# A change to a kernel

A Trainium2 kernel in Tile. Each change is traced through the code before it is run; then its result is given, and at the end why.

## The inputs

From the reference program:

~~~python
D_MODEL = 1024
BATCH = 1
SEQ = 512
DEPTH = 2
N_MIXERS = 2
N_GLA = (DEPTH + 1) // 2
N_MLA = DEPTH // 2
EPS = 1e-6
GLA_HEADS = 4
GLA_DK = D_MODEL // 2 // GLA_HEADS
GLA_DV = D_MODEL // GLA_HEADS
GLA_GATE_RANK = 16
GLA_TAU = 16.0
GLA_CHUNK = 64
MLA_HEADS = 8
MLA_NOPE = 128
MLA_ROPE = 64
MLA_VDIM = 128
MLA_Q_RANK = 384
MLA_KV_RANK = 256
ROPE_THETA = 10000.0
Q_BLOCK = 128
D_FF = -(-8 * D_MODEL // (3 * 256)) * 256
kernel_name = "hybrid_gla_mla_adaln_trunk"
_drawn_inputs = setup_inputs
def setup_inputs(seed: int = 0) -> dict:
    key = jax.random.key(seed)
    ks = jax.random.split(key, 24)
    D = D_MODEL
    f32 = jnp.float32
    def w(k, shape, fan_in):
        return jax.random.normal(k, shape, f32) * (fan_in ** -0.5)
    def gain(k, shape):
        return 1.0 + 0.02 * jax.random.normal(k, shape, f32)
    x = jax.random.normal(ks[0], (BATCH, SEQ, D), f32)
    c = jax.random.normal(ks[1], (BATCH, D), f32)
    offsets = jax.random.randint(ks[2], (BATCH, 1), 0, 4096, dtype=jnp.int32)
    positions = offsets + jnp.arange(SEQ, dtype=jnp.int32)[None, :]
    gla_in = 2 * GLA_HEADS * GLA_DK + 2 * GLA_HEADS * GLA_DV + GLA_GATE_RANK
    mla_in = MLA_Q_RANK + MLA_KV_RANK + MLA_ROPE
    return {
        "x": x,
        "c": c,
        "positions": positions,
        "ada_w": w(ks[3], (DEPTH, D, 6 * D), D),
        "ada_b": 0.02 * jax.random.normal(ks[4], (DEPTH, 6 * D), f32),
        "norm_mix": gain(ks[5], (DEPTH, D)),
        "norm_ffn": gain(ks[6], (DEPTH, D)),
        "gla_w_in": w(ks[7], (N_GLA, D, gla_in), D),
        "gla_w_gate": w(ks[8], (N_GLA, GLA_GATE_RANK, GLA_HEADS * GLA_DK), GLA_GATE_RANK),
        "gla_b_gate": 0.1 * jax.random.normal(ks[9], (N_GLA, GLA_HEADS * GLA_DK), f32),
        "gla_g_out": gain(ks[10], (N_GLA, GLA_DV)),
        "gla_w_out": w(ks[11], (N_GLA, GLA_HEADS * GLA_DV, D), GLA_HEADS * GLA_DV),
        "mla_w_in": w(ks[12], (N_MLA, D, mla_in), D),
        "mla_g_q": gain(ks[13], (N_MLA, MLA_Q_RANK)),
        "mla_w_q_up": w(ks[14], (N_MLA, MLA_Q_RANK, MLA_HEADS * (MLA_NOPE + MLA_ROPE)), MLA_Q_RANK),
        "mla_g_kv": gain(ks[15], (N_MLA, MLA_KV_RANK)),
        "mla_w_kv_up": w(ks[16], (N_MLA, MLA_KV_RANK, MLA_HEADS * (MLA_NOPE + MLA_VDIM)), MLA_KV_RANK),
        "mla_w_out": w(ks[17], (N_MLA, MLA_HEADS * MLA_VDIM, D), MLA_HEADS * MLA_VDIM),
        "ffn_w_in": w(ks[18], (DEPTH, D, 2 * D_FF), D),
        "ffn_w_out": w(ks[19], (DEPTH, D_FF, D), D_FF),
        "final_norm": gain(ks[20], (D,)),
    }
def setup_inputs(seed=0):
    import zlib
    import numpy as np
    out = dict(_drawn_inputs(seed))
    spreads = {}
    factors = {'norm_mix': 3.167,
     'norm_ffn': 3.002,
     'gla_g_out': 5.271,
     'mla_g_q': 8.0,
     'mla_g_kv': 8.0,
     'final_norm': 2.957}
    for name, (base, spread) in spreads.items():
        noise = np.random.default_rng([zlib.crc32(name.encode()), seed]).standard_normal(out[name].shape)
        drawn = base * np.exp(spread * noise) if base else spread * noise
        out[name] = __import__('jax').numpy.asarray(drawn.astype(out[name].dtype))
    for name, factor in factors.items():
        out[name] = (out[name] * factor).astype(out[name].dtype)
    return out
~~~

## The kernel

This version passes the check below. Parts that the changes do not touch are left out, as marked.

~~~python
from contextlib import ExitStack
import numpy as np
import concourse.bass as bass
import concourse.tile as tile
from concourse import mybir
from concourse._compat import with_exitstack
F32 = mybir.dt.float32
F32R = mybir.dt.float32r
BF16 = mybir.dt.bfloat16
I32 = mybir.dt.int32
AF = mybir.ActivationFunctionType
ALU = mybir.AluOpType
AX = mybir.AxisListType
PSUM = bass.MemoryType.PSUM
P = 128
D = 1024
S = 512
KD = D // P
NT = S // P
EPS = 1e-6
H = 4
DK = 128
DV = 256
RANK = 16
TAU = 16.0
MH = 8
NOPE = 128
ROPE = 64
VD = 128
QR = 384
KVR = 256
DFF = 2816
NFF = DFF // P
FF_CHUNKS = ((0, 8), (8, 15), (15, 22))
LEVELS = (1, 2, 4, 8, 16, 32, 64)
C_ADAB = 0
C_NMIX = 96
C_NFFN = 112
C_FIN = 128
C_GOUT = 136
C_BG = 138
C_GQ = 142
C_GKV = 145
C_FREQ = 147
NC_COL = 148
K_ID = 0
K_CAUS = 128
NK_COL = 256
MAGIC = 12582912.0
TWO_PI = 6.283185307179586476925286766559
# ... lines 51 to 63 left out
def trunk(ctx: ExitStack, tc: tile.TileContext, t: dict, out: bass.AP):
    nc = tc.nc
    cst = ctx.enter_context(tc.tile_pool(name="cst", bufs=1))
    wp = ctx.enter_context(tc.tile_pool(name="wp", bufs=3))
    ap_ = ctx.enter_context(tc.tile_pool(name="ada", bufs=2))
    ring = ctx.enter_context(tc.tile_pool(name="ring", bufs=1))
    sm = ctx.enter_context(tc.tile_pool(name="sm", bufs=4))
    att = ctx.enter_context(tc.tile_pool(name="att", bufs=2))
    psm = ctx.enter_context(tc.tile_pool(name="psm", bufs=4, space=PSUM))
    psa = ctx.enter_context(tc.tile_pool(name="psa", bufs=4, space=PSUM))
    NRING = 54
    def R(name, dt=F32, cols=S):
        return ring.tile([P, cols], dt, tag="ring", name=name, bufs=NRING)
    def bank(name):
        return psm.tile([P, S], F32, tag="mm", name=name)
    def abank(name):
        return psa.tile([P, S], F32, tag="aux", name=name)
    cols = cst.tile([P, NC_COL], F32, name="cols")
    kc = cst.tile([P, NK_COL], F32, name="kc")
    lm = cst.tile([P, 7 * 64], I32, name="lm")
    cact = cst.tile([P, D], F32, name="cact")
    x = [cst.tile([P, S], F32, name=f"x{k}") for k in range(KD)]
    ident = kc[:, K_ID:K_ID + P]
    ones = cst.tile([P, 1], F32, name="ones")
    nc.vector.memset(ones, 1.0)
    identr = cst.tile([P, P], F32R, name="identr")
    causr = cst.tile([P, P], F32R, name="causr")
    nc.scalar.dma_start(out=cact, in_=t["c"].to_broadcast([P, D]))
    nc.scalar.dma_start(out=cols, in_=t["cols"])
    nc.scalar.dma_start(out=kc, in_=t["kc"])
    nc.scalar.dma_start(out=lm, in_=t["lm"])
    for k in range(KD):
        nc.sync.dma_start(out=x[k], in_=t["x"][k])
    nc.scalar.activation(out=cact, in_=cact, func=AF.Silu)
    nc.vector.tensor_copy(out=identr, in_=ident)
    nc.vector.tensor_copy(out=causr, in_=kc[:, K_CAUS:K_CAUS + P])
    mod = [[cst.tile([P, KD], F32, name=f"mod{l}_{g}") for g in range(6)] for l in range(2)]
    def ada(l, g, k):
        n = g * KD + k
        w = ap_.tile([P, D], F32, tag="adaw", name="adaw")
        nc.sync.dma_start(out=w, in_=t["ada"][l * 48 + n])
        junk = ap_.tile([P, D], BF16, tag="junk", name="junk", bufs=1)
        m = mod[l][g][:, k:k + 1]
        acc = sm.tile([P, 1], F32, tag="adac", name="adac")
        nc.vector.scalar_tensor_tensor(out=junk, in0=w, scalar=1.0, in1=cact,
                                       op0=ALU.mult, op1=ALU.mult, accum_out=acc)
        nc.vector.tensor_tensor(out=m, in0=acc, in1=cols[:, C_ADAB + l * 48 + n:C_ADAB + l * 48 + n + 1],
                                op=ALU.add)
    gs_t = [[cst.tile([P, KD], F32, name=f"gs{l}_{j}") for j in range(2)] for l in range(2)]
    def gain(l, j, k):
        base = (C_NMIX if j == 0 else C_NFFN) + l * KD + k
        nc.vector.scalar_tensor_tensor(out=gs_t[l][j][:, k:k + 1], in0=mod[l][1 + 3 * j][:, k:k + 1],
                                       scalar=1.0, in1=cols[:, base:base + 1],
                                       op0=ALU.add, op1=ALU.mult)
    last = {}
    def wunit(src, n=1024, home=None):
        raw = wp.tile([P, 1024], F32, tag="raw", name="raw")
        nc.sync.dma_start(out=raw[:, :n], in_=src)
        if home is None:
            wh = wp.tile([P, 1024], F32R, tag="wh", name="wh")
            wl = wp.tile([P, 1024], F32R, tag="wl", name="wl")
        else:
            wh, wl = home
        nc.scalar.copy(out=wh[:, :n], in_=raw[:, :n])
        ins = nc.vector.tensor_tensor(out=wl[:, :n], in0=raw[:, :n], in1=wh[:, :n].bitcast(F32), op=ALU.subtract)
        last["w"] = ins.ins
        return wh, wl
    def mm3(ps, a, b, start, stop):
        (ah, al), (bh, bl) = a, b
        nc.tensor.matmul(ps, lhsT=ah, rhs=bh, start=start, stop=False)
        nc.tensor.matmul(ps, lhsT=ah, rhs=bl, start=False, stop=False)
        nc.tensor.matmul(ps, lhsT=al, rhs=bh, start=False, stop=stop)
    def sl(pair, *idx):
        return pair[0][idx], pair[1][idx]
    FULL = slice(0, S)
    HALVES = (slice(0, S // 2), slice(S // 2, S))
    def proj(ps, w, rhs, wk0=0, c=FULL):
        n = len(rhs)
        for k in range(n):
            wc = slice((wk0 + k) * P, (wk0 + k + 1) * P)
            mm3(ps[:, c], sl(w, slice(None), wc), sl(rhs[k], slice(None), c), k == 0, k == n - 1)
    def split(src, name, hi_scale=None):
        hi = R(name + "h", F32R)
        lo = R(name + "l", F32R)
        nc.scalar.copy(out=hi, in_=src)
        nc.vector.tensor_tensor(out=lo, in0=src, in1=hi.bitcast(F32), op=ALU.subtract)
        return hi, lo
    def rsqrt_small(y, v, n):
        y0 = sm.tile([P, n], I32, tag="rs_y", name="rs_y")
# ... lines 153 to 155 left out
        for it in range(3):
            a = sm.tile([P, n], F32, tag="rs_a", name="rs_a")
            b = sm.tile([P, n], F32, tag="rs_b", name="rs_b")
            nc.vector.tensor_tensor(out=a, in0=cur, in1=cur, op=ALU.mult)
            nc.vector.scalar_tensor_tensor(out=b, in0=a, scalar=-0.5, in1=v, op0=ALU.mult, op1=ALU.mult)
            o = y if it == 2 else sm.tile([P, n], F32, tag="rs_o", name="rs_o")
# ... lines 162 to 164 left out
    def rstd_stats(acc, width, name, c=FULL):
        n = (c.stop - c.start) // P
        with tc.high_priority():
            st = abank(name + "_st")
            for i in range(n):
                nc.tensor.matmul(st[:, i:i + 1], lhsT=acc[:, c.start + i * P:c.start + (i + 1) * P], rhs=ones,
                                 start=(i == 0), stop=(i == n - 1))
            v = sm.tile([P, n], F32, tag="rs_v", name="rs_v")
            nc.vector.tensor_scalar(out=v, in0=st[:, :n], scalar1=1.0 / width, scalar2=EPS,
                                    op0=ALU.mult, op1=ALU.add)
            y = sm.tile([P, n], F32, tag="rs_f", name="rs_f")
            rsqrt_small(y, v, n)
        return y
    def rstd_spread(y, r, name, c=FULL):
        n = (c.stop - c.start) // P
        with tc.high_priority():
            bc = abank(name + "_bc")
            for i in range(n):
                nc.tensor.matmul(bc[:, i * P:(i + 1) * P], lhsT=y[:, i:i + 1].to_broadcast([P, P]), rhs=ident,
                                 start=(i == 0), stop=(i == n - 1))
            nc.scalar.copy(out=r[:, c], in_=bc[:, :n * P])
    def rstd_bcast(acc, width, name):
        r = R(name + "_r")
        rstd_spread(rstd_stats(acc, width, name), r, name)
        return r
    class SumSq:
        def __init__(self):
            self.acc = R("acc")
            self.begun = set()
        def add(self, src, c=FULL):
            if all(i in self.begun for i in range(c.start, c.stop, P)):
                sq = R("sq")
                nc.scalar.activation(out=sq[:, c], in_=src, func=AF.Square)
                nc.vector.tensor_tensor(out=self.acc[:, c], in0=self.acc[:, c], in1=sq[:, c], op=ALU.add)
            else:
                nc.scalar.activation(out=self.acc[:, c], in_=src, func=AF.Square)
                self.begun |= set(range(c.start, c.stop, P))
    def modulated(hk, k, l, j, rstd, c=FULL):
        hi, lo = hk
        u = R("u")
        nc.vector.scalar_tensor_tensor(out=u[:, c], in0=x[k][:, c], scalar=gs_t[l][j][:, k:k + 1], in1=rstd[:, c],
                                       op0=ALU.mult, op1=ALU.mult)
        sh = mod[l][3 * j][:, k:k + 1]
        nc.scalar.activation(out=hi[:, c], in_=u[:, c], func=AF.Identity, bias=sh)
        nc.vector.scalar_tensor_tensor(out=lo[:, c], in0=u[:, c], scalar=sh, in1=hi[:, c].bitcast(F32),
                                       op0=ALU.add, op1=ALU.subtract)
    def h_tiles():
        return [(R("hh", F32R), R("hl", F32R)) for _ in range(KD)]
    def residual(ps, k, l, j, ss, c=FULL):
        ins = nc.vector.scalar_tensor_tensor(out=x[k][:, c], in0=ps[:, c], scalar=mod[l][2 + 3 * j][:, k:k + 1],
                                             in1=x[k][:, c], op0=ALU.mult, op1=ALU.add)
        if ss is not None:
            ss.add(x[k][:, c], c)
        return ins
    def att_tiles():
        return (att.tile([P, 1664], F32R, tag="ah", name="ah"), att.tile([P, 1664], F32R, tag="al", name="al"))
    def att_split(dst, view, src, pview=lambda a: a):
        hi, lo = view(dst[0]), view(dst[1])
        nc.scalar.copy(out=hi, in_=pview(src))
        nc.vector.tensor_tensor(out=lo, in0=pview(src), in1=hi.bitcast(F32), op=ALU.subtract)
    NH = 3
    def out_proj(src, rhs, l, j, nk=KD):
        for n in range(KD):
            w = wunit(src[n], nk * P)
            ps = bank("op")
            proj(ps, w, rhs)
            residual(ps, n, l, j, None)
    def boundary(src, rhs, l, j, nk, name, also=None, grp=None, gl_=None, gj=None, take=None):
        ss = SumSq()
        A, B = HALVES
        nf = KD - NH
        for n in range(nf):
            w = wunit(src[n], nk * P)
            ps = bank("op")
            proj(ps, w, rhs)
            ins = residual(ps, n, l, j, ss)
            if also is not None:
                with tc.issue_after(ins.ins):
                    also(n)
                    if n >= 2:
                        also(n + 3)
        gw = []
        if grp is not None:
            gw = [wunit(grp[u], home=att_tiles()) for u in range(2)]
        ws = [wunit(src[n], nk * P) for n in range(nf, KD)]
        rstd = R("rstd")
        h = h_tiles() if grp is not None else None
        def half(n, c, cut_=None):
            ps = bank("op") if c is A else abank("op")
            for k in range(nk):
                wc = slice(k * P, (k + 1) * P)
                mm3(ps[:, c], sl(ws[n - nf], slice(None), wc), sl(rhs[k], slice(None), c), k == 0, k == nk - 1)
                if cut_ is not None and k == 2:
                    cut_()
# ... lines 259 to 266 left out
        with tc.manual_schedule(engines={mybir.EngineType.PE}):
# ... lines 268 to 277 left out
            with tc.issue_after(last["rs"]):
# ... lines 279 to 282 left out
                group(A, pa, range(2, 6))
                rstd_spread(yb, rstd, name, B)
                group(A, pa, range(6, 8))
                pb = [abank("fg") for _ in range(4)]
                group(B, pb, range(0, 8))
            take(A, pa)
            take(B, pb)
        return h
    ss = SumSq()
    for k in range(KD):
        ss.add(x[k])
    rstd = rstd_bcast(ss.acc, D, "n0")
    h = h_tiles()
    pko = [bank(f"ko{i}") for i in range(4)] + [abank(f"ko{i}") for i in range(4, 8)]
    for k in range(KD):
        with tc.issue_after(last["rs"]):
            ada(0, 1, k)
            ada(0, 0, k)
            gain(0, 0, k)
            w = wunit(t["gla_ko"][k])
        modulated(h[k], k, 0, 0, rstd)
        for i in range(8):
            mm3(pko[i], sl(w, slice(None), slice(i * P, (i + 1) * P)), h[k], k == 0, k == KD - 1)
    wg = R("wg")
    nc.sync.dma_start(out=wg[:RANK], in_=t["wg"])
    wgh, wgl = R("wgh", F32R), R("wgl", F32R)
    nc.scalar.copy(out=wgh[:RANK], in_=wg[:RANK])
    nc.vector.tensor_tensor(out=wgl[:RANK], in0=wg[:RANK], in1=wgh[:RANK].bitcast(F32), op=ALU.subtract)
    gh, gl = R("glrh", F32R), R("glrl", F32R)
    nc.scalar.copy(out=gh[:RANK], in_=pko[0][:RANK])
    nc.vector.tensor_tensor(out=gl[:RANK], in0=pko[0][:RANK], in1=gh[:RANK].bitcast(F32), op=ALU.subtract)
    qk = {}
    def take(nm, hd, ps):
        r = R(nm)
        if nm == "q":
            nc.scalar.mul(r, ps, DK ** -0.5)
        else:
            nc.scalar.copy(out=r, in_=ps)
        qk[(nm, hd)] = r
    heads = {}
    def log_gate(hd):
        ps = abank("gate")
        c = slice(hd * DK, (hd + 1) * DK)
        mm3(ps, (wgh[:RANK, c], wgl[:RANK, c]), (gh[:RANK], gl[:RANK]), True, True)
        b = cols[:, C_BG + hd:C_BG + hd + 1]
        a = R("lga")
        nc.scalar.activation(out=a, in_=ps, func=AF.Abs, bias=b)
        nc.scalar.activation(out=a, in_=a, func=AF.Exp, scale=-1.0)
        nc.scalar.activation(out=a, in_=a, func=AF.Ln, bias=1.0)
        la = R("la")
        nc.vector.tensor_scalar(out=la, in0=ps, scalar1=b, scalar2=0.0, op0=ALU.add, op1=ALU.min)
        nc.vector.tensor_tensor(out=la, in0=la, in1=a, op=ALU.subtract)
        e1 = R("e1")
        nc.scalar.activation(out=e1, in_=la, func=AF.Exp, scale=1.0 / TAU)
        tt = R("tt")
        off, prev, n = 0, la, S
        offs = {}
        while n > 2:
            n //= 2
            pv = prev.rearrange("p (a b) -> p a b", b=2)
            nc.vector.tensor_tensor(out=tt[:, off:off + n], in0=pv[:, :, 0], in1=pv[:, :, 1], op=ALU.add)
            offs[S // n] = off
            prev = tt[:, off:off + n]
            off += n
        et = R("et")
        nc.scalar.activation(out=et[:, :off], in_=tt[:, :off], func=AF.Exp, scale=1.0 / TAU)
        heads[hd] = dict(e1=e1, et=et, offs=offs)
    def head_setup(hd):
        d = heads[hd]
        qs, kr = qk[("q", hd)], qk[("k", hd)]
        dg = R("dg")
        ps = abank("lv0")
        for i in range(NT):
            c = slice(i * P, (i + 1) * P)
            nc.tensor.matmul(ps[:, c], lhsT=kr[:, c], rhs=qs[:, c], start=(i == 0), stop=(i == NT - 1))
        nc.vector.tensor_tensor(out=dg.rearrange("p (a b) -> p a b", b=P),
                                in0=ps.rearrange("p (a b) -> p a b", b=P),
                                in1=ident[:, None, :].to_broadcast([P, NT, P]), op=ALU.mult)
        qf = R("qf")
        nc.vector.tensor_tensor(out=qf, in0=qs, in1=d["e1"], op=ALU.mult)
        d.update(kr=kr, qf=qf, dg=dg)
    def level(hd, li, s):
        d = heads[hd]
        kr, qf, dg = d["kr"], d["qf"], d["dg"]
        ps = abank("lv")
        for i in range(NT):
            c = slice(i * P, (i + 1) * P)
            nc.tensor.matmul(ps[:, i * 64:(i + 1) * 64], lhsT=kr[:, c],
                             rhs=qf[:, c].rearrange("p (a b s) -> p a b s", b=2, s=s)[:, :, 1, :],
                             start=(i == 0), stop=(i == NT - 1))
        na = 64 // s
        o = dg.rearrange("p (t a b s) -> p t a b s", t=NT, b=2, s=s)[:, :, :, 1, :]
        mk = lm[:, li * 64:(li + 1) * 64]
        dd = ps[:, :256]
        if 1 < s < 64:
            mk = mk.rearrange("p (a s) -> p a s", s=s)[:, None, :, :].to_broadcast([P, NT, na, s])
            dd = dd.rearrange("p (t a s) -> p t a s", t=NT, s=s)
        else:
            o = o.rearrange("p t a s -> p t (a s)")
            mk = mk[:, None, :].to_broadcast([P, NT, 64])
            dd = dd.rearrange("p (t a) -> p t a", t=NT)
        nc.vector.copy_predicated(out=o, mask=mk, data=dd)
    def decay(hd, s):
        d = heads[hd]
        e = d["e1"] if s == 1 else d["et"][:, d["offs"][s]:d["offs"][s] + S // s]
        na = S // (2 * s)
        ev = e.rearrange("p (a b) -> p a b", b=2)
        qv = d["qf"].rearrange("p (a b s) -> p a b s", b=2, s=s)[:, :, 1, :]
        kv = d["kr"].rearrange("p (a b s) -> p a b s", b=2, s=s)[:, :, 0, :]
        nc.vector.tensor_tensor(out=qv, in0=qv, in1=ev[:, :, 0:1].to_broadcast([P, na, s]), op=ALU.mult)
        nc.vector.tensor_tensor(out=kv, in0=kv, in1=ev[:, :, 1:2].to_broadcast([P, na, s]), op=ALU.mult)
    def scores(hd):
        d = heads[hd]
        kr, qf = d["kr"], d["qf"]
        pa = abank("od_a")
        pb = abank("od_b")
        c = [slice(i * P, (i + 1) * P) for i in range(NT)]
        nc.tensor.matmul(pa[:, 0:P], lhsT=kr[:, c[0]], rhs=qf[:, c[1]], start=True, stop=False)
        nc.tensor.matmul(pa[:, P:2 * P], lhsT=kr[:, c[2]], rhs=qf[:, c[3]], start=False, stop=True)
        decay(hd, 128)
        nc.tensor.matmul(pb[:, 0:256], lhsT=kr[:, c[0]], rhs=qf[:, 256:512], start=True, stop=False)
        nc.tensor.matmul(pb[:, 256:512], lhsT=kr[:, c[1]], rhs=qf[:, 256:512], start=False, stop=True)
        a = att_tiles()
        at4 = lambda x, o, n, step, cnt: bass.AP(x.tensor, x.offset + o, [list(x.ap[0]), [step, cnt], [1, n]])
        two = lambda w: (lambda x: x.rearrange("p (a b) -> p a b", b=w))
        att_split(a, lambda x: at4(x, 0, P, S, 4), d["dg"], two(P))
        att_split(a, lambda x: at4(x, P, P, 2 * S, 2), pa[:, :256], two(P))
        att_split(a, lambda x: at4(x, 256, 256, 384, 2), pb, two(256))
        d["a"] = a
    def att_pv(po, v, vc, a):
        for j in range(NT):
            n = S - j * P
            mm3(po[:, j * P:], sl(v[j], slice(None), vc), sl(a, slice(None), slice(j * S, j * S + n)),
                j == 0, j == NT - 1)
    vt = {}
    def v_units(g):
        pv = [bank(f"v{i}") for i in range(NT)]
        for u in range(4):
            w = wunit(t["gla_v"][g * 4 + u])
            for kk in range(2):
                k = 2 * u + kk
                for i in range(NT):
                    mm3(pv[i], sl(h[k], slice(None), slice(i * P, (i + 1) * P)),
                        sl(w, slice(None), slice(kk * S, (kk + 1) * S)), k == 0, k == KD - 1)
            if u == 3:
                for i in range(NT):
                    vt[(g, i)] = split(pv[i], "v")
            yield
    def pv_head(hd):
        d = heads[hd]
        g, hh = divmod(hd, 2)
        ssq = SumSq()
        o = []
        for dv in range(2):
            ps = abank("pv")
            att_pv(ps, [vt[(g, j)] for j in range(NT)], slice(hh * DV + dv * P, hh * DV + (dv + 1) * P), d["a"])
            ot = R("o")
            nc.scalar.copy(out=ot, in_=ps)
            ssq.add(ot)
            o.append(ot)
        return o, rstd_bcast(ssq.acc, DV, "no")
    oh = {}
    sr = {}
    def r_tile(n):
        w = wunit(t["gla_r"][n])
        ps = bank("r")
        proj(ps, w, h)
        sr[n] = R("sr")
        nc.scalar.activation(out=sr[n], in_=ps, func=AF.Silu)
    def o_out(hd, o, rs):
        for dv in range(2):
            u = R("ou")
            nc.vector.scalar_tensor_tensor(out=u, in0=o[dv], scalar=cols[:, C_GOUT + dv:C_GOUT + dv + 1],
                                           in1=rs, op0=ALU.mult, op1=ALU.mult)
            last["o"] = nc.vector.tensor_tensor(out=u, in0=u, in1=sr[hd * 2 + dv], op=ALU.mult)
            oh[hd * 2 + dv] = split(u, "oh")
    w = wunit(t["gla_qk"][0])
    take("q", 0, pko[1])
    take("k", 0, pko[2])
    take("k", 1, pko[4])
    take("q", 2, pko[5])
    log_gate(0)
    take("q", 1, pko[3])
    take("k", 2, pko[6])
    take("q", 3, pko[7])
    log_gate(1)
    head_setup(0)
    ps = bank("qk")
    proj(ps, w, h)
    take("k", 3, ps)
    log_gate(2)
    head_setup(1)
    log_gate(3)
    head_setup(2)
    head_setup(3)
    fill = v_units(0)
    for li, s in enumerate(LEVELS):
        for hd in range(H):
            level(hd, li, s)
            decay(hd, s)
        next(fill, None)
    for _ in fill:
        pass
    scores(0)
    scores(1)
    fill = v_units(1)
    next(fill)
    r0 = pv_head(0)
    next(fill)
    r1 = pv_head(1)
    next(fill)
    next(fill)
    scores(2)
    r_tile(0)
    r_tile(1)
    o_out(0, *r0)
    scores(3)
    r_tile(2)
    r_tile(3)
    o_out(1, *r1)
    r2 = pv_head(2)
    r_tile(4)
    r_tile(5)
    o_out(2, *r2)
    r3 = pv_head(3)
    with tc.issue_after(last["o"].ins):
        for k in range(KD):
            ada(0, 2, k)
    r_tile(6)
    r_tile(7)
    o_out(3, *r3)
    oh = [oh[i] for i in range(KD)]
    pend_ada = [(0, 5, k) for k in range(KD)] + [(1, g, k) for g in (1, 0, 2, 4, 3, 5) for k in range(KD)]
    def more_ada(n):
        for _ in range(min(n, len(pend_ada))):
            l, g, k = pend_ada.pop(0)
            ada(l, g, k)
            if g in (1, 4):
                gain(l, g // 3, k)
    def also(n):
        ada(0, 4, n)
        ada(0, 3, n)
        gain(0, 1, n)
    rot = {}
    def rotary():
        pos = R("pos", I32)
        nc.sync.dma_start(out=pos, in_=t["pos"].to_broadcast([P, S]))
        ang = R("ang")
        nc.vector.tensor_copy(out=ang, in_=pos)
        nc.vector.tensor_scalar(out=ang, in0=ang, scalar1=cols[:, C_FREQ:C_FREQ + 1], scalar2=None, op0=ALU.mult)
        kk_ = R("kk")
        def reduce_by(magic, parts):
            nc.vector.tensor_scalar(out=kk_, in0=ang, scalar1=1.0 / TWO_PI, scalar2=magic, op0=ALU.mult, op1=ALU.add)
            nc.vector.tensor_scalar(out=kk_, in0=kk_, scalar1=-magic, scalar2=None, op0=ALU.add)
            for p in parts:
                nc.vector.scalar_tensor_tensor(out=ang, in0=kk_, scalar=-p, in1=ang, op0=ALU.mult, op1=ALU.add)
        reduce_by(MAGIC * 4096.0, _parts(7, 7))
        reduce_by(MAGIC, _parts(11, 4))
        PI = TWO_PI / 2
        nc.vector.tensor_scalar(out=ang, in0=ang, scalar1=3.1415925, scalar2=-3.1415925, op0=ALU.min, op1=ALU.max)
        sin, cos = R("sin"), R("cos")
        nc.scalar.activation(out=sin, in_=ang, func=AF.Sin)
        nc.scalar.activation(out=ang, in_=ang, func=AF.Abs)
        nc.vector.tensor_scalar(out=ang, in0=ang, scalar1=-1.0, scalar2=PI / 2, op0=ALU.mult, op1=ALU.add)
        nc.scalar.activation(out=cos, in_=ang, func=AF.Sin)
        rot["sin"], rot["cos"] = sin, cos
    def ffn(l, prev):
        act = {}
        def glu(i, pg, pu, c=FULL):
            if i not in act:
                act[i] = R("acth", F32R), R("actl", F32R)
            hi, lo = act[i]
            sg = R("sg")
            nc.scalar.activation(out=sg[:, c], in_=pg[:, c], func=AF.Silu)
            ins = nc.vector.tensor_tensor(out=sg[:, c], in0=sg[:, c], in1=pu[:, c], op=ALU.mult)
            nc.scalar.copy(out=hi[:, c], in_=sg[:, c])
            nc.vector.tensor_tensor(out=lo[:, c], in0=sg[:, c], in1=hi[:, c].bitcast(F32), op=ALU.subtract)
            return ins
        def take(c, ps):
            glu(0, ps[0], ps[1], c)
            glu(1, ps[2], ps[3], c)
        h = prev(grp=t["ffn_s"][l * 4:(l + 1) * 4], gl_=l, gj=1, take=take)
        for ci, (a, b) in enumerate(FF_CHUNKS):
            for i in range(max(a, 2), b):
                pr = []
                for gu in range(2):
                    w = wunit(t["ffn_in"][l * 40 + (i - 2) * 2 + gu])
                    ps = bank("f")
                    proj(ps, w, h)
                    pr.append(ps)
                ins = glu(i, *pr)
                if l == 0:
                    with tc.issue_after(ins.ins):
                        more_ada(3)
                        if i == 16:
                            rotary()
            src, rhs = t[f"ffn_o{ci}"][l * KD:(l + 1) * KD], [act[i] for i in range(a, b)]
            if ci < 2:
                out_proj(src, rhs, l, 1, nk=b - a)
        return lambda **kw: boundary(src, rhs, l, 1, b - a, f"nf{l}", **kw)
    nxt = ffn(0, lambda **kw: boundary(t["gla_wo"], oh, 0, 0, KD, "nm0", also=also, **kw))
    kvraw = [R("kvraw") for _ in range(2)]
    kraw = R("kraw")
    cqraw = [R("cqraw") for _ in range(3)]
    def take_c(c, ps):
        for r, p_ in zip(kvraw + [kraw, cqraw[0]], ps):
            nc.scalar.copy(out=r[:, c], in_=p_[:, c])
    h = nxt(grp=t["mla_in"], gl_=1, gj=0, take=take_c)
    def latent(raw, gcol, width, name):
        s2 = SumSq()
        for r in raw:
            s2.add(r)
        rs = rstd_bcast(s2.acc, width, name)
        o = []
        for i, r in enumerate(raw):
            nc.vector.scalar_tensor_tensor(out=r, in0=r, scalar=gcol[:, i:i + 1], in1=rs,
                                           op0=ALU.mult, op1=ALU.mult)
            o.append(split(r, name))
        return o
    ckv = latent(kvraw, cols[:, C_GKV:C_GKV + 2], KVR, "ckv")
    for i in range(2):
        w = wunit(t["mla_in2"][i])
        ps = bank("cq")
        proj(ps, w, h)
        nc.scalar.copy(out=cqraw[1 + i], in_=ps)
    sin, cos = rot["sin"], rot["cos"]
    krb = R("krb")
    HP = P // 2
    nc.vector.tensor_tensor(out=krb[:HP], in0=kraw[HP:], in1=sin[HP:], op=ALU.mult)
    nc.vector.tensor_tensor(out=krb[HP:], in0=kraw[:HP], in1=sin[:HP], op=ALU.mult)
    nc.vector.tensor_tensor(out=kraw, in0=kraw, in1=cos, op=ALU.mult)
    nc.vector.tensor_tensor(out=kraw[:HP], in0=kraw[:HP], in1=krb[:HP], op=ALU.subtract)
    nc.vector.tensor_tensor(out=kraw[HP:], in0=kraw[HP:], in1=krb[HP:], op=ALU.add)
    krh, krl = split(kraw, "krp")
    mv = {}
    def v_half(half):
        w = wunit(t["mla_v"][half])
        for i in range(NT):
            ps = abank("mv")
            for k in range(2):
                mm3(ps, sl(ckv[k], slice(None), slice(i * P, (i + 1) * P)),
                    sl(w, slice(None), slice(k * S, (k + 1) * S)), k == 0, k == 1)
            mv[(half, i)] = split(ps, "mv")
    oh2 = []
    qn, kn = {}, {}
    def kn_proj(half):
        w = wunit(t["mla_kn"][half])
        for hd in range(4 * half, 4 * half + 4):
            pk = abank("pk")
            proj(pk, w, ckv, wk0=2 * (hd % 4))
            kn[hd] = split(pk, "kn")
    v_half(0)
    kn_proj(0)
    gq = cst.tile([P, 3], F32, name="gq")
    nc.vector.tensor_scalar(out=gq, in0=cols[:, C_GQ:C_GQ + 3], scalar1=(NOPE + ROPE) ** -0.5, scalar2=None,
                            op0=ALU.mult)
    cq = latent(cqraw, gq, QR, "cq")
    qstack = {}
    def rope_group(g):
        pr = []
        for i in range(2):
            w = wunit(t["mla_qr"][g * 2 + i], 3 * P)
            ps = abank("qr")
            proj(ps, w, cq)
            pr.append(ps)
        r1, r2, tmp = R("r1"), R("r2"), R("tmp")
        nc.vector.tensor_tensor(out=r1, in0=pr[0], in1=cos, op=ALU.mult)
        nc.vector.tensor_tensor(out=tmp, in0=pr[1], in1=sin, op=ALU.mult)
        nc.vector.tensor_tensor(out=r1, in0=r1, in1=tmp, op=ALU.subtract)
        tmp = R("tmp")
        nc.vector.tensor_tensor(out=r2, in0=pr[0], in1=sin, op=ALU.mult)
        nc.vector.tensor_tensor(out=tmp, in0=pr[1], in1=cos, op=ALU.mult)
        nc.vector.tensor_tensor(out=r2, in0=r2, in1=tmp, op=ALU.add)
        s1 = split(r1, "r1s")
        s2 = split(r2, "r2s")
        for j in range(4):
            st = R("qst", F32R)
            rows = slice(j * 32, (j + 1) * 32)
            for n, src in enumerate((s1[0], s1[1], s2[0], s2[1])):
                nc.gpsimd.dma_start(out=st[n * 32:(n + 1) * 32], in_=src[rows])
            qstack[g * 4 + j] = st
    def qn_proj(hd):
        w = wunit(t["mla_qn"][hd], 3 * P)
        pq = abank("pq")
        proj(pq, w, cq)
        qn[hd] = split(pq, "qn")
    def scores2(hd):
        q, k_ = qn.pop(hd), kn.pop(hd)
        st = qstack.pop(hd)
        pt = []
        for qt in range(NT):
            n = (qt + 1) * P
            qc = slice(qt * P, (qt + 1) * P)
            ps = bank("sc")
            mm3(ps[:, :n], sl(q, slice(None), qc), (k_[0][:, :n], k_[1][:, :n]), True, False)
            nc.tensor.matmul(ps[:, :n], lhsT=st[:, qc], rhs=krh[:, :n], start=False, stop=False)
            nc.tensor.matmul(ps[:, :n], lhsT=st[:, qc], rhs=krl[:, :n], start=False, stop=False)
            nc.tensor.matmul(ps[:, n - P:n], lhsT=identr, rhs=causr, start=False, stop=True)
            mx = sm.tile([P, 1], F32, tag="mx", name="mx")
            nc.vector.tensor_reduce(out=mx, in_=ps[:, :n], axis=AX.X, op=ALU.max, negate=True)
            p = R("p")
            sum_ = sm.tile([P, 1], F32, tag="sum", name="sum")
            nc.scalar.activation(out=p[:, :n], in_=ps[:, :n], func=AF.Exp, bias=mx, accum_out=sum_)
            inv = sm.tile([P, 1], F32, tag="inv", name="inv")
            nc.vector.reciprocal(out=inv, in_=sum_)
            nc.vector.tensor_scalar(out=p[:, :n], in0=p[:, :n], scalar1=inv, scalar2=None, op0=ALU.mult)
            pt.append(p)
        prob[hd] = pt
    def transpose2(hd):
        pt = prob.pop(hd)
        a = att_tiles()
        for j in range(NT):
            tp = abank("tp")
            for qt in range(j, NT):
                nc.tensor.transpose(out=tp[:, (qt - j) * P:(qt - j + 1) * P], in_=pt[qt][:, j * P:(j + 1) * P],
                                    identity=ident)
            n = S - j * P
            att_split(a, lambda x: x[:, j * S:j * S + n], tp[:, :n])
        atts[hd] = a
    def pv2(hd):
        po = abank("po")
        half, hh = divmod(hd, 4)
        att_pv(po, [mv[(half, j)] for j in range(NT)], slice(hh * VD, (hh + 1) * VD), atts.pop(hd))
        oh2.append(split(po, "oh2"))
    prob, atts = {}, {}
    with tc.manual_schedule(engines={mybir.EngineType.PE}):
        rope_group(0)
        qn_proj(0)
        qn_proj(1)
        scores2(0)
        for hd in range(MH):
            if hd == 2:
                v_half(1)
            if hd == 3:
                kn_proj(1)
            if hd + 1 < MH:
                scores2(hd + 1)
            transpose2(hd)
            if hd + 2 < MH:
                qn_proj(hd + 2)
            if hd == 1:
                rope_group(1)
            pv2(hd)
    nxt = ffn(1, lambda **kw: boundary(t["mla_wo"], oh2, 1, 0, KD, "nm1", **kw))
    rstd = nxt()
    for c in HALVES:
        for k in range(KD):
            y = R("y")
            nc.vector.scalar_tensor_tensor(out=y[:, c], in0=x[k][:, c], scalar=cols[:, C_FIN + k:C_FIN + k + 1],
                                           in1=rstd[:, c], op0=ALU.mult, op1=ALU.mult)
            nc.sync.dma_start(out=out[k][:, c], in_=y[:, c])
def _pack(inp):
    f = lambda n: np.ascontiguousarray(np.asarray(inp[n]))
    d = {}
    def kouter(cols_list):
        w = np.concatenate(cols_list, axis=1)
        return np.ascontiguousarray(w.reshape(w.shape[0] // P, P, w.shape[1]))
    def outer(w):
        K, N = w.shape
        return np.ascontiguousarray(
            w.reshape(K // P, P, N // P, P).transpose(2, 1, 0, 3).reshape(N // P, P, K))
    def pairs(w):
        K, N = w.shape
        return np.ascontiguousarray(
            w.reshape(K // 256, 2, P, N).transpose(0, 2, 1, 3).reshape(K // 256, P, 2 * N))
# ... lines 748 to 753 left out
    def put(base, v):
        v = np.asarray(v).reshape(-1, P).T
        colv[:, base:base + v.shape[1]] = v
# ... lines 757 to 765 left out
    put(C_FREQ, np.tile(inv_freq, 4))
# ... lines 767 to 802 left out
    cq, ckv, kr = np.split(mw, [QR, QR + KVR], axis=1)
# ... lines 804 to 821 left out
def kernel(**inputs):
# ... lines 823 to 826 left out
    aps = {n: nc.dram_tensor(f"in_{n}", a.shape, mybir.dt.from_np(a.dtype), kind="ExternalInput").ap()
           for n, a in arrays.items()}
    out = nc.dram_tensor("out", (KD, P, S), F32, kind="ExternalOutput").ap()
# ... lines 830 to 834 left out
~~~

## The check

Each version is built for the chip and then run in the instruction-level simulator with its race detector on. The run must end, and the outputs must be finite and agree with the reference within bounds. A version can fail by a data race, a semaphore race, a deadlock, NaN or inf, wrong values, a read of memory that it has not written, or a refusal by the build. The simulator fills memory that was never written with NaN and refuses most reads of bytes that still belong to an earlier tile. Tile gives a tile its slot at its first write; tiles of one tag take their slots in the order in which the code first writes them, while other ready work may be reordered; a deadlock over slots is found when the kernel is built. The race detector takes semaphore waits and drains, with what follows from them, as order. Queue order serves between TensorE's matmuls and transposes, except in the row-tile case below; on another engine it does not order a compute instruction's write after an earlier compute instruction's read, whatever the distance. It also counts as data races, when nothing orders them, two engines on one PSUM bank and 32-partition quadrant, reads included; two matmuls from different row tiles of one tiling mode into one bank and quadrant; and two Pool instructions in which different Q7 cores both read or both write the same 16 partitions, the cores being counted from each operand's start partition. A wait on an engine's compute instruction covers its earlier compute instructions. Most reads of SBUF or PSUM bytes last written under another tensor's name are refused, padding included.

## Change 1, to the kernel above

~~~diff
--- before.py
+++ after.py
@@ -88,15 +88,11 @@
     nc.vector.memset(ones, 1.0)
     identr = cst.tile([P, P], F32R, name="identr")
     causr = cst.tile([P, P], F32R, name="causr")
-    nc.scalar.dma_start(out=cact, in_=t["c"].to_broadcast([P, D]))
-    nc.scalar.dma_start(out=cols, in_=t["cols"])
-    nc.scalar.dma_start(out=kc, in_=t["kc"])
-    nc.scalar.dma_start(out=lm, in_=t["lm"])
     for k in range(KD):
         nc.sync.dma_start(out=x[k], in_=t["x"][k])
-    nc.scalar.activation(out=cact, in_=cact, func=AF.Silu)
-    nc.vector.tensor_copy(out=identr, in_=ident)
-    nc.vector.tensor_copy(out=causr, in_=kc[:, K_CAUS:K_CAUS + P])
+    nc.scalar.dma_start(out=kc, in_=t["kc"])
+    nc.scalar.dma_start(out=cols, in_=t["cols"])
+    nc.sync.dma_start(out=cact, in_=t["c"].to_broadcast([P, D]))
     mod = [[cst.tile([P, KD], F32, name=f"mod{l}_{g}") for g in range(6)] for l in range(2)]
     def ada(l, g, k):
         n = g * KD + k
@@ -241,8 +237,6 @@
             if also is not None:
                 with tc.issue_after(ins.ins):
                     also(n)
-                    if n >= 2:
-                        also(n + 3)
         gw = []
         if grp is not None:
             gw = [wunit(grp[u], home=att_tiles()) for u in range(2)]
@@ -291,18 +285,28 @@
     ss = SumSq()
     for k in range(KD):
         ss.add(x[k])
-    rstd = rstd_bcast(ss.acc, D, "n0")
+    nc.scalar.activation(out=cact, in_=cact, func=AF.Silu)
+    y0 = rstd_stats(ss.acc, D, "n0")
+    ada(0, 1, 0)
+    ada(0, 0, 0)
+    gain(0, 0, 0)
+    rstd = R("rstd")
+    rstd_spread(y0, rstd, "n0")
     h = h_tiles()
     pko = [bank(f"ko{i}") for i in range(4)] + [abank(f"ko{i}") for i in range(4, 8)]
     for k in range(KD):
         with tc.issue_after(last["rs"]):
-            ada(0, 1, k)
-            ada(0, 0, k)
-            gain(0, 0, k)
+            if k > 0:
+                ada(0, 1, k)
+                ada(0, 0, k)
+                gain(0, 0, k)
             w = wunit(t["gla_ko"][k])
         modulated(h[k], k, 0, 0, rstd)
         for i in range(8):
             mm3(pko[i], sl(w, slice(None), slice(i * P, (i + 1) * P)), h[k], k == 0, k == KD - 1)
+    nc.sync.dma_start(out=lm, in_=t["lm"])
+    nc.vector.tensor_copy(out=identr, in_=ident)
+    nc.vector.tensor_copy(out=causr, in_=kc[:, K_CAUS:K_CAUS + P])
     wg = R("wg")
     nc.sync.dma_start(out=wg[:RANK], in_=t["wg"])
     wgh, wgl = R("wgh", F32R), R("wgl", F32R)
@@ -320,33 +324,40 @@
             nc.scalar.copy(out=r, in_=ps)
         qk[(nm, hd)] = r
     heads = {}
-    def log_gate(hd):
-        ps = abank("gate")
-        c = slice(hd * DK, (hd + 1) * DK)
-        mm3(ps, (wgh[:RANK, c], wgl[:RANK, c]), (gh[:RANK], gl[:RANK]), True, True)
-        b = cols[:, C_BG + hd:C_BG + hd + 1]
-        a = R("lga")
-        nc.scalar.activation(out=a, in_=ps, func=AF.Abs, bias=b)
-        nc.scalar.activation(out=a, in_=a, func=AF.Exp, scale=-1.0)
-        nc.scalar.activation(out=a, in_=a, func=AF.Ln, bias=1.0)
-        la = R("la")
-        nc.vector.tensor_scalar(out=la, in0=ps, scalar1=b, scalar2=0.0, op0=ALU.add, op1=ALU.min)
-        nc.vector.tensor_tensor(out=la, in0=la, in1=a, op=ALU.subtract)
-        e1 = R("e1")
-        nc.scalar.activation(out=e1, in_=la, func=AF.Exp, scale=1.0 / TAU)
-        tt = R("tt")
+    def log_gates():
+        ps, a, la, e1, tt = [], [], [], [], []
+        for hd in range(H):
+            p_ = abank("gate")
+            c = slice(hd * DK, (hd + 1) * DK)
+            mm3(p_, (wgh[:RANK, c], wgl[:RANK, c]), (gh[:RANK], gl[:RANK]), True, True)
+            b = cols[:, C_BG + hd:C_BG + hd + 1]
+            a.append(R("lga"))
+            nc.scalar.activation(out=a[hd], in_=p_, func=AF.Abs, bias=b)
+            la.append(R("la"))
+            nc.vector.tensor_scalar(out=la[hd], in0=p_, scalar1=b, scalar2=0.0, op0=ALU.add, op1=ALU.min)
+        for hd in range(H):
+            nc.scalar.activation(out=a[hd], in_=a[hd], func=AF.Exp, scale=-1.0)
+        for hd in range(H):
+            nc.scalar.activation(out=a[hd], in_=a[hd], func=AF.Ln, bias=1.0)
+            nc.vector.tensor_tensor(out=la[hd], in0=la[hd], in1=a[hd], op=ALU.subtract)
+        for hd in range(H):
+            e1.append(R("e1"))
+            nc.scalar.activation(out=e1[hd], in_=la[hd], func=AF.Exp, scale=1.0 / TAU)
+            tt.append(R("tt"))
         off, prev, n = 0, la, S
         offs = {}
         while n > 2:
             n //= 2
-            pv = prev.rearrange("p (a b) -> p a b", b=2)
-            nc.vector.tensor_tensor(out=tt[:, off:off + n], in0=pv[:, :, 0], in1=pv[:, :, 1], op=ALU.add)
+            for hd in range(H):
+                pv = prev[hd].rearrange("p (a b) -> p a b", b=2)
+                nc.vector.tensor_tensor(out=tt[hd][:, off:off + n], in0=pv[:, :, 0], in1=pv[:, :, 1], op=ALU.add)
             offs[S // n] = off
-            prev = tt[:, off:off + n]
+            prev = [t_[:, off:off + n] for t_ in tt]
             off += n
-        et = R("et")
-        nc.scalar.activation(out=et[:, :off], in_=tt[:, :off], func=AF.Exp, scale=1.0 / TAU)
-        heads[hd] = dict(e1=e1, et=et, offs=offs)
+        for hd in range(H):
+            et = R("et")
+            nc.scalar.activation(out=et[:, :off], in_=tt[hd][:, :off], func=AF.Exp, scale=1.0 / TAU)
+            heads[hd] = dict(e1=e1[hd], et=et, offs=offs)
     def head_setup(hd):
         d = heads[hd]
         qs, kr = qk[("q", hd)], qk[("k", hd)]
@@ -424,10 +435,14 @@
                 for i in range(NT):
                     mm3(pv[i], sl(h[k], slice(None), slice(i * P, (i + 1) * P)),
                         sl(w, slice(None), slice(kk * S, (kk + 1) * S)), k == 0, k == KD - 1)
+            if g == 1 or u > 1:
+                with tc.issue_after(last["w"]):
+                    more_ada(1 + g)
             if u == 3:
                 for i in range(NT):
                     vt[(g, i)] = split(pv[i], "v")
             yield
+    pvs = {}
     def pv_head(hd):
         d = heads[hd]
         g, hh = divmod(hd, 2)
@@ -438,91 +453,104 @@
             att_pv(ps, [vt[(g, j)] for j in range(NT)], slice(hh * DV + dv * P, hh * DV + (dv + 1) * P), d["a"])
             ot = R("o")
             nc.scalar.copy(out=ot, in_=ps)
-            ssq.add(ot)
+            with tc.high_priority():
+                ssq.add(ot)
             o.append(ot)
-        return o, rstd_bcast(ssq.acc, DV, "no")
+        pvs[hd] = o, ssq
+    def o_stats(hd):
+        o, ssq = pvs[hd]
+        pvs[hd] = o, rstd_stats(ssq.acc, DV, "no")
     oh = {}
     sr = {}
-    def r_tile(n):
+    def r_tile(n, cut_=None):
         w = wunit(t["gla_r"][n])
+        with tc.issue_after(last["w"]):
+            more_ada(1)
         ps = bank("r")
-        proj(ps, w, h)
+        for k in range(KD):
+            mm3(ps, sl(w, slice(None), slice(k * P, (k + 1) * P)), h[k], k == 0, k == KD - 1)
+            if cut_ is not None and k == 4:
+                cut_()
         sr[n] = R("sr")
         nc.scalar.activation(out=sr[n], in_=ps, func=AF.Silu)
-    def o_out(hd, o, rs):
+    def o_spread(hd):
+        o, y = pvs[hd]
+        rs = R("no_r")
+        rstd_spread(y, rs, "no")
+        u = [R("ou") for _ in range(2)]
+        with tc.high_priority():
+            for dv in range(2):
+                nc.vector.scalar_tensor_tensor(out=u[dv], in0=o[dv], scalar=cols[:, C_GOUT + dv:C_GOUT + dv + 1],
+                                               in1=rs, op0=ALU.mult, op1=ALU.mult)
+        pvs[hd] = u
+    def o_out(hd):
         for dv in range(2):
-            u = R("ou")
-            nc.vector.scalar_tensor_tensor(out=u, in0=o[dv], scalar=cols[:, C_GOUT + dv:C_GOUT + dv + 1],
-                                           in1=rs, op0=ALU.mult, op1=ALU.mult)
-            last["o"] = nc.vector.tensor_tensor(out=u, in0=u, in1=sr[hd * 2 + dv], op=ALU.mult)
+            u = pvs[hd][dv]
+            nc.vector.tensor_tensor(out=u, in0=u, in1=sr[hd * 2 + dv], op=ALU.mult)
             oh[hd * 2 + dv] = split(u, "oh")
-    w = wunit(t["gla_qk"][0])
-    take("q", 0, pko[1])
-    take("k", 0, pko[2])
-    take("k", 1, pko[4])
-    take("q", 2, pko[5])
-    log_gate(0)
-    take("q", 1, pko[3])
-    take("k", 2, pko[6])
-    take("q", 3, pko[7])
-    log_gate(1)
-    head_setup(0)
-    ps = bank("qk")
-    proj(ps, w, h)
-    take("k", 3, ps)
-    log_gate(2)
-    head_setup(1)
-    log_gate(3)
-    head_setup(2)
-    head_setup(3)
-    fill = v_units(0)
-    for li, s in enumerate(LEVELS):
-        for hd in range(H):
-            level(hd, li, s)
-            decay(hd, s)
-        next(fill, None)
-    for _ in fill:
-        pass
-    scores(0)
-    scores(1)
-    fill = v_units(1)
-    next(fill)
-    r0 = pv_head(0)
-    next(fill)
-    r1 = pv_head(1)
-    next(fill)
-    next(fill)
-    scores(2)
-    r_tile(0)
-    r_tile(1)
-    o_out(0, *r0)
-    scores(3)
-    r_tile(2)
-    r_tile(3)
-    o_out(1, *r1)
-    r2 = pv_head(2)
-    r_tile(4)
-    r_tile(5)
-    o_out(2, *r2)
-    r3 = pv_head(3)
-    with tc.issue_after(last["o"].ins):
-        for k in range(KD):
-            ada(0, 2, k)
-    r_tile(6)
-    r_tile(7)
-    o_out(3, *r3)
-    oh = [oh[i] for i in range(KD)]
-    pend_ada = [(0, 5, k) for k in range(KD)] + [(1, g, k) for g in (1, 0, 2, 4, 3, 5) for k in range(KD)]
+    pend_ada = ([(0, 2, k) for k in range(KD)] + [(0, g, k) for k in range(KD) for g in (4, 3)] +
+                [(0, 5, k) for k in range(KD)] + [(1, g, k) for g in (1, 0, 2, 4, 3, 5) for k in range(KD)])
     def more_ada(n):
         for _ in range(min(n, len(pend_ada))):
             l, g, k = pend_ada.pop(0)
             ada(l, g, k)
             if g in (1, 4):
                 gain(l, g // 3, k)
+    w = wunit(t["gla_qk"][0])
+    take("q", 0, pko[1])
+    take("k", 0, pko[2])
+    take("k", 1, pko[4])
+    take("q", 1, pko[3])
+    take("q", 2, pko[5])
+    take("k", 2, pko[6])
+    take("q", 3, pko[7])
+    with tc.manual_schedule(engines={mybir.EngineType.PE}):
+        log_gates()
+        ps = bank("qk")
+        proj(ps, w, h)
+        take("k", 3, ps)
+        v0, v1 = v_units(0), v_units(1)
+        next(v0)
+        next(v0)
+        for hd in range(H):
+            head_setup(hd)
+        fill = [lambda: next(v0), lambda: next(v0), lambda: r_tile(0), lambda: r_tile(1), lambda: next(v1),
+                lambda: next(v1), lambda: next(v1)]
+        for li, s in enumerate(LEVELS):
+            for hd in range(H):
+                level(hd, li, s)
+                decay(hd, s)
+            fill[li]()
+        scores(0)
+        scores(1)
+        next(v1)
+        pv_head(0)
+        r_tile(2)
+        scores(2)
+        o_stats(0)
+        pv_head(1)
+        scores(3)
+        r_tile(3)
+        o_spread(0)
+        o_out(0)
+        o_stats(1)
+        pv_head(2)
+        r_tile(4)
+        o_spread(1)
+        o_out(1)
+        o_stats(2)
+        pv_head(3)
+        r_tile(5)
+        o_spread(2)
+        o_out(2)
+        o_stats(3)
+        r_tile(6)
+        r_tile(7, lambda: o_spread(3))
+        o_out(3)
+    oh = [oh[i] for i in range(KD)]
     def also(n):
-        ada(0, 4, n)
-        ada(0, 3, n)
-        gain(0, 1, n)
+        if n < 3:
+            more_ada(2)
     rot = {}
     def rotary():
         pos = R("pos", I32)
@@ -588,23 +616,30 @@
         for r, p_ in zip(kvraw + [kraw, cqraw[0]], ps):
             nc.scalar.copy(out=r[:, c], in_=p_[:, c])
     h = nxt(grp=t["mla_in"], gl_=1, gj=0, take=take_c)
-    def latent(raw, gcol, width, name):
-        s2 = SumSq()
-        for r in raw:
-            s2.add(r)
-        rs = rstd_bcast(s2.acc, width, name)
-        o = []
-        for i, r in enumerate(raw):
-            nc.vector.scalar_tensor_tensor(out=r, in0=r, scalar=gcol[:, i:i + 1], in1=rs,
-                                           op0=ALU.mult, op1=ALU.mult)
-            o.append(split(r, name))
+    def latent(raw, gcol, y, name):
+        with tc.high_priority():
+            rs = R(name + "_r")
+            rstd_spread(y, rs, name)
+            o = []
+            for i, r in enumerate(raw):
+                nc.vector.scalar_tensor_tensor(out=r, in0=r, scalar=gcol[:, i:i + 1], in1=rs,
+                                               op0=ALU.mult, op1=ALU.mult)
+                o.append(split(r, name))
         return o
-    ckv = latent(kvraw, cols[:, C_GKV:C_GKV + 2], KVR, "ckv")
+    skv = SumSq()
+    skv.add(kvraw[0])
+    skv.add(kvraw[1])
+    scq = SumSq()
+    scq.add(cqraw[0])
+    ykv = rstd_stats(skv.acc, KVR, "ckv")
+    ckv = latent(kvraw, cols[:, C_GKV:C_GKV + 2], ykv, "ckv")
     for i in range(2):
         w = wunit(t["mla_in2"][i])
         ps = bank("cq")
         proj(ps, w, h)
-        nc.scalar.copy(out=cqraw[1 + i], in_=ps)
+        with tc.high_priority():
+            nc.scalar.copy(out=cqraw[1 + i], in_=ps)
+            scq.add(cqraw[1 + i])
     sin, cos = rot["sin"], rot["cos"]
     krb = R("krb")
     HP = P // 2
@@ -618,11 +653,12 @@
     def v_half(half):
         w = wunit(t["mla_v"][half])
         for i in range(NT):
-            ps = abank("mv")
+            ps = bank("mv") if half == 0 else abank("mv")
             for k in range(2):
                 mm3(ps, sl(ckv[k], slice(None), slice(i * P, (i + 1) * P)),
                     sl(w, slice(None), slice(k * S, (k + 1) * S)), k == 0, k == 1)
             mv[(half, i)] = split(ps, "mv")
+            yield
     oh2 = []
     qn, kn = {}, {}
     def kn_proj(half):
@@ -631,12 +667,13 @@
             pk = abank("pk")
             proj(pk, w, ckv, wk0=2 * (hd % 4))
             kn[hd] = split(pk, "kn")
-    v_half(0)
-    kn_proj(0)
+            yield
+    def run(gen, n=None):
+        for _ in gen if n is None else zip(range(n), gen):
+            pass
     gq = cst.tile([P, 3], F32, name="gq")
     nc.vector.tensor_scalar(out=gq, in0=cols[:, C_GQ:C_GQ + 3], scalar1=(NOPE + ROPE) ** -0.5, scalar2=None,
                             op0=ALU.mult)
-    cq = latent(cqraw, gq, QR, "cq")
     qstack = {}
     def rope_group(g):
         pr = []
@@ -666,11 +703,11 @@
         pq = abank("pq")
         proj(pq, w, cq)
         qn[hd] = split(pq, "qn")
-    def scores2(hd):
-        q, k_ = qn.pop(hd), kn.pop(hd)
-        st = qstack.pop(hd)
-        pt = []
-        for qt in range(NT):
+    def scores2(hd, qts):
+        q, k_ = qn[hd], kn[hd]
+        st = qstack[hd]
+        pt = prob.setdefault(hd, [])
+        for qt in qts:
             n = (qt + 1) * P
             qc = slice(qt * P, (qt + 1) * P)
             ps = bank("sc")
@@ -687,17 +724,21 @@
             nc.vector.reciprocal(out=inv, in_=sum_)
             nc.vector.tensor_scalar(out=p[:, :n], in0=p[:, :n], scalar1=inv, scalar2=None, op0=ALU.mult)
             pt.append(p)
-        prob[hd] = pt
     def transpose2(hd):
         pt = prob.pop(hd)
         a = att_tiles()
-        for j in range(NT):
+        for js in ((0,), (1,), (2, 3)):
             tp = abank("tp")
-            for qt in range(j, NT):
-                nc.tensor.transpose(out=tp[:, (qt - j) * P:(qt - j + 1) * P], in_=pt[qt][:, j * P:(j + 1) * P],
-                                    identity=ident)
-            n = S - j * P
-            att_split(a, lambda x: x[:, j * S:j * S + n], tp[:, :n])
+            off = 0
+            for j in js:
+                for qt in range(j, NT):
+                    nc.tensor.transpose(out=tp[:, off:off + P], in_=pt[qt][:, j * P:(j + 1) * P], identity=ident)
+                    off += P
+            off = 0
+            for j in js:
+                n = S - j * P
+                att_split(a, lambda x: x[:, j * S:j * S + n], tp[:, off:off + n])
+                off += n
         atts[hd] = a
     def pv2(hd):
         po = abank("po")
@@ -706,22 +747,31 @@
         oh2.append(split(po, "oh2"))
     prob, atts = {}, {}
     with tc.manual_schedule(engines={mybir.EngineType.PE}):
+        vg, kg = v_half(0), kn_proj(0)
+        run(vg, 2)
+        ycq = rstd_stats(scq.acc, QR, "cq")
+        run(vg)
+        run(kg, 1)
+        cq = latent(cqraw, gq, ycq, "cq")
+        run(kg)
         rope_group(0)
         qn_proj(0)
         qn_proj(1)
-        scores2(0)
+        scores2(0, range(NT))
         for hd in range(MH):
-            if hd == 2:
-                v_half(1)
-            if hd == 3:
-                kn_proj(1)
-            if hd + 1 < MH:
-                scores2(hd + 1)
-            transpose2(hd)
             if hd + 2 < MH:
                 qn_proj(hd + 2)
+            if hd + 1 < MH:
+                scores2(hd + 1, range(2))
+            transpose2(hd)
             if hd == 1:
                 rope_group(1)
+            if hd == 2:
+                run(kn_proj(1))
+            if hd == 4:
+                run(v_half(1))
+            if hd + 1 < MH:
+                scores2(hd + 1, range(2, NT))
             pv2(hd)
     nxt = ffn(1, lambda **kw: boundary(t["mla_wo"], oh2, 1, 0, KD, "nm1", **kw))
     rstd = nxt()
~~~

### Trace

1. The diff, hunk by hunk.
- Head: `cols`, `kc`, `cact` loads reordered, `cact` on sync; the `lm` load, Silu, `identr` and `causr` copies moved.
- `boundary`: the extra `also(n + 3)` goes.
- Start: `rstd_bcast` split into `y0 = rstd_stats`, first ada/gain, `rstd_spread`; `if k > 0` guards the rest; `lm`, `identr`, `causr` written after the ko loop.
- `log_gates`: four heads stage by stage; aux banks, ring tiles.
- `v_units`, `r_tile`: `more_ada` inside; `cut_` in `r_tile`.
- `pv_head`, `o_stats`, `o_spread`, `o_out`: RMS of the head output in stages through `pvs`.
- GLA driver under `manual_schedule` for PE; `pend_ada` now holds 24 more entries first.
- `latent` takes `y`; `skv`, `scq` sums are outside.
- `v_half`, `kn_proj` become generators; `v_half(0)` uses tag mm.
- `scores2` in parts; `transpose2` packs j=2,3 in one bank; the head loop is reordered.

2. Moved constants. Who reads `kc` first? `rstd_spread(y0, ...)` uses `rhs=ident`, after `nc.scalar.dma_start(out=kc...)`. `cact` is loaded, then Silu, then `ada(0, 1, 0)`. `cols` is loaded before ada adds the bias column. `lm` is first read in `level`, `identr` and `causr` in `scores2`, all later than their new writes. `ones` is still memset at the top. Closed.

3. First ada. For k=0, `mod[0][1][:,0]`, `mod[0][0][:,0]` and `gs_t[0][0][:,0]` are written before the loop, the other seven columns inside it before `modulated(h[k], ...)`. The `y0` tile, tag rs_f with 4 slots, lives over ada, which uses tag adac. No overlap of tags. The local `y0` of `rsqrt_small` is its own name.

4. Are enough modulation columns written in time? The list starts with 8 entries (0,2,k), then 16 of (0,4,k),(0,3,k). Calls: `if g == 1 or u > 1: more_ada(1 + g)` gives 2 for v0 (u=2,3) and 4×2=8 for v1; eight `r_tile` calls give 8. That is 18. The first residual reads mod[0][2], entries 0 to 7, done. `also(n)` with n=0,1,2 pops 2 each: 6 more, 24 in all. The last is (0,3,7). `group` for the ffn comes after the n loop, so every `gs_t[0][1]` and `mod[0][3]` column is written first; `gain(l, g // 3, k)` with g=4 gives j=1, correct. Then ffn 0 pops 3 for each of i=2..21, 60 against 56 left; the first 8 (mod[0][5]) are gone by i=4, before `out_proj` of chunk 0. Closed by 24 = 24.

5. `log_gates`. Gate tiles: 4 of tag aux, all held by ko4..7 until `take("k",1)`, `take("q",2)`, `take("k",2)`, `take("q",3)`, which precede the block. Each gate bank is read by Abs and by `tensor_scalar`, then is free. Arithmetic: Abs+bias, Exp, Ln, min(ps+b,0) minus it, as before. Tree: n=256 reads `prev[hd]` = la, writes tt[0:256]; n=128 reads tt[0:256], writes 256:384; the last, n=2, records offs[256]. `prev = [t_[:, off:off + n] ...]` is taken before `off += n`, right. `et` reads `:off`, all written.

6. PSUM order in the GLA driver, with PE in code order. Tag mm: ko0 is read by gh/gl, ko1..3 by takes; "qk" takes one and `take("k", 3, ps)` frees it. v0 holds 4 mm banks for two units; can anything ask for mm before its splits? `head_setup` and `level` use `abank`; fill[0] and fill[1] finish v0 (2+2=4 yields, splits before the fourth). `r_tile(0)`, `r_tile(1)` then use mm. v1 opens at fill[4], three units, and the fourth `next(v1)` comes after scores(0), scores(1), which are aux only. `r_tile(2)` follows. Seven levels meet seven fill entries. In `r_tile(7)`, `cut_` runs at k=4 and writes an aux bank while r accumulates in an mm bank; `start=True` there clears only its own bank, by the Trainium skill's "PSUM — Partial Sum Buffer" page on zero regions. Aux needs at most the present two plus older ones already being evacuated.

7. Ring slots, limit 54. During log_gates: h 16, q/k 7, wgh/wgl/gh/gl 4, lga 4, la 4, e1 4, tt 4 = 43 even with nothing freed. After head_setup: h 16, kr 4, qf 4, dg 4, e1 4, et 4 = 36; v0 splits 44; sr0, sr1 46. scores(0), scores(1) release 5 each: 36; v1 splits 44; pv_head(0) adds acc, sq, two o: 48. scores(2) drops 5, pv_head(1) then ends the use of vt group 0, 8 more. Each o_out adds 4 and drops two u and two sr. At the end h 16 + oh 16 plus a few. Never at 54.

8. Attention tiles, 2 slots. scores(0), scores(1) take both; scores(2) follows pv_head(0), scores(3) follows pv_head(1). Those readers come earlier in PE order, so the third and fourth tiles can be written. The boundary's `home=att_tiles()` comes after pv_head(3). Closed.

9. Head output. `pvs[hd]` goes (o, ssq), (o, y), then u. o_out(0) needs sr0, sr1; o_out(1) sr2, sr3; o_out(2) sr4, sr5 with r_tile(5) before; o_out(3) sr6, sr7. Every stats/spread pair closes before the next stats, so one rs_f tile is live.

10. Latents. skv gets both kvraw tiles. scq gets cqraw[0], then cqraw[1], cqraw[2] after each copy, all 384 rows, before `ycq`. `latent` scales raw in place after the squares; Tile orders that write behind the Square reads. `gq` is written before `latent(cqraw, gq, ...)`.

11. Generators. `zip(range(n), gen)` asks the range first, so `run(vg, 2)` consumes exactly two; `run(vg)` ends it; `run(kg, 1)` then `run(kg)` gives kn0..3. `run(kn_proj(1))` at hd=2 precedes scores2(4) at hd=3; `rope_group(1)` at hd=1 gives qst 4..7; `run(v_half(1))` at hd=4 precedes pv2(4). qn(hd+1) exists each trip, since qn0, qn1 come first and `qn_proj(hd + 2)` follows.

12. `transpose2`. js=(0,): 4 blocks, 512 columns. js=(1,): 384. js=(2,3): j=2 writes 0:256, j=3 writes 256:384; reads are `tp[:, 0:256]` to x[1024:1280] and `tp[:, 256:384]` to x[1536:1664]. All read columns are written, and nothing accumulates. The lambda runs at once, so j is current. `pt` is appended in order 0,1 then 2,3.

13. Ring in MLA. At hd=1 in rope_group(1): krh/krl 2, sin/cos 2, ckv 4, mv 8, kn 4, cq 6, qst 2, qn 4, oh2 2, p 2 = 36, plus r1, r2, two tmp, four splits, four qst = 48. At hd=2 after kn_proj(1) and the remaining p tiles: 2+4+8+10+6+5+4+4+4 = 47. At hd=3 with scores2(4) half done: 2+4+8+8+6+4+4+6+6 = 48, and 50 with the next two p tiles only if transpose2(3) had not released 4. v_half(1) comes after pv2(3) ended mv group 0. Below 54. p tiles of hd and hd+1 never exceed 6.

14. Row tiles: the 16-row gate matmuls write aux banks whose earlier ko matmuls were evacuated by ScalarE takes, and later 128-row matmuls there wait for Abs and `tensor_scalar`. Semaphore waits lie between, so queue order is not relied on.

15. Unseen lines: the inside of `boundary` and `rsqrt_small` is partly left out; the printed uses need only `last["rs"]` and `last["w"]`. `last["o"]` is no longer set, and its only printed reader went too.

16. Weighing. No fault was found. The riskiest new thing is slot order under the fixed PE order, with v0/v1 holding all four mm banks; the line that closes it is the `fill` list, which finishes v0 before `r_tile(0)` and v1 before `r_tile(2)`, with ring peaks near 48 of 54. The values keep the same arithmetic. The forecast is a pass.

Verdict before the run: it passes the check (chance of passing: 85 in 100).

### Result

The version passed the check.

## Why change 1 passed

A near version read memory that it had not written, or went out of bounds:

~~~text
RuntimeError: Attempt to read data for sbuf tensor gs0_1_119 (id: 34) accessed memory that's uninitialized
~~~

From that version to this one:

~~~diff
--- before.py
+++ after.py
@@ -438,5 +438,5 @@
             if g == 1 or u > 1:
                 with tc.issue_after(last["w"]):
-                    more_ada(1)
+                    more_ada(1 + g)
             if u == 3:
                 for i in range(NT):
@@ -550,5 +550,5 @@
     oh = [oh[i] for i in range(KD)]
     def also(n):
-        if n < 4:
+        if n < 3:
             more_ada(2)
     rot = {}
~~~

The tightest place is the schedule of modulation columns. `pend_ada` opens with 8 entries for `mod[0][2]` and 16 for `(0, 4, k)`, `(0, 3, k)`, so 24 must be popped before the first boundary's modulation reads `gs_t[0][1]` and `mod[0][3]`.

With `more_ada(1 + g)` the counts are 2 in `v_units(0)`, 8 in `v_units(1)`, 8 in the `r_tile` calls and 6 in `also` under `if n < 3`. That makes 24, exactly enough. The last entry is `(0, 3, 7)`, and `(0, 4, 7)` just before it runs `gain(0, 1, 7)`.

The near version had `more_ada(1)` and `if n < 4`: 2 + 4 + 8 + 8 = 22. Entries `(0, 4, 7)` and `(0, 3, 7)` were left, so column 7 of `gs_t[0][1]` was not yet written. The message names `gs0_1_119` as uninitialized, which fits that column; the column itself is likely, as the message does not print it.

The deciding rule comes from the message and the stated check: the simulator refuses most reads of never-written SBUF, this one included, and Tile only orders accesses the code makes and cannot supply a write that comes later in it. The earlier kernel called `also(n)` and, for `n >= 2`, `also(n + 3)`, covering all eight columns.

On a chip. No chip run of this version is shown, and a pass in the simulator leaves that open.

The trace in hindsight. The forecast was right. Step 4 decided it: 18 pops, then 6, equal to the 24 needed; the near version's 22 confirms that count.

False parts: step 6, "holds 4 mm banks for two units": `v_units(0)` holds them for four. Step 7, "= 43 even with nothing freed" omits four `et` and `wg`, at least 48. Step 7, "release 5 each: 36": `e1` is last read in `decay(hd, 1)`, so each releases 4, leaving 34, then 42 after the v1 splits. "scores(2) drops 5" is likewise 4. Step 16 credits the `fill` list with finishing v1 before `r_tile(2)`: the list runs only three of its units, and the `next(v1)` after `scores(1)` runs the fourth, with the splits.

Step 4's boundary order and step 15 rested partly on left-out lines. Step 6's aux bound was a guess. The pass settles the doubts about slot deadlock and unwritten columns in the simulator.

To carry over. When per-column setup work is moved into a shared pending list and popped at scattered call sites, sum the pops before the first consumer, including the trips a guard such as `if n < 3` allows, and compare with the entries that consumer needs.
